# A change to a kernel

A Trainium2 kernel in raw Bass. Each change is traced through the code before it is run; then its result is given, and at the end why.

## The inputs

From the reference program:

~~~python
D_MODEL = 1024
BATCH = 1
SEQ = 512
DEPTH = 1
HG_WIDTH = D_MODEL // 2
HG_HEAD_DIM = 128
HG_HEADS = HG_WIDTH // HG_HEAD_DIM
ML_WIDTH = D_MODEL - HG_WIDTH
ML_V_DIM = 128
ML_HEADS = ML_WIDTH // ML_V_DIM
ML_QK_DIM = ML_V_DIM // 2
D_MIX = HG_WIDTH + ML_WIDTH
CONV_WIDTH = 4
D_FF = 2816
CHUNK = 64
EPS = 1e-6
SPLIT_SIZES = (HG_WIDTH, HG_WIDTH, HG_WIDTH, HG_WIDTH,
               ML_HEADS * ML_QK_DIM, ML_HEADS * ML_QK_DIM,
               ML_WIDTH, ML_WIDTH,
               ML_HEADS, ML_HEADS)
D_IN = 4 * HG_WIDTH + 2 * ML_HEADS * ML_QK_DIM + 2 * ML_WIDTH + 2 * ML_HEADS
DEPTH_2 = 2
MEM_LEN = 256
SGU_BLOCK = 128
A_GROUPS = 4
A_WIDTH = D_MODEL // 2
A_GROUP_DIM = A_WIDTH // A_GROUPS
POOL_WINDOWS = (2, 4, 8, 16)
B_WIDTH = D_MODEL // 2
B_GROUP_DIM = B_WIDTH // len(POOL_WINDOWS)
C_WIDTH = D_MODEL
CONV_K = 3
XATTN_HEADS = 4
XATTN_HEAD_DIM = D_MODEL // XATTN_HEADS
D_FF_2 = ((8 * D_MODEL // 3 + 127) // 128) * 128
FFN_CONV_K = 3
LN_EPS = 1e-5
def setup_inputs(seed=0):
    out = dict(first_inputs(seed))
    for name, value in second_inputs(seed + 1).items():
        if name != "x":
            out[name + "_2"] = value
    return out
def setup_inputs(seed=0):
    import zlib
    import numpy as np
    out = dict(_drawn_inputs(seed))
    spreads = {}
    factors = {'conv_b': 4.13,
     'sgu_ln_g_2': 6.784,
     'sgu_ln_b_2': 24.619,
     'sgu_b_2': 3.022,
     'ffn_conv_b_2': 8.0,
     'pool_scale_2': 3.492}
    for name, (base, spread) in spreads.items():
        noise = np.random.default_rng([zlib.crc32(name.encode()), seed]).standard_normal(out[name].shape)
        drawn = base * np.exp(spread * noise) if base else spread * noise
        out[name] = __import__('jax').numpy.asarray(drawn.astype(out[name].dtype))
    for name, factor in factors.items():
        out[name] = (out[name] * factor).astype(out[name].dtype)
    return out
~~~

## The kernel

This version passes the check below. Parts that the changes do not touch are left out, as marked.

~~~python
import concourse.bass as bass
from concourse import mybir
from contextlib import ExitStack
P = 128
T = 512
D = 1024
KD = D // P
FF = 2816
KF = FF // P
MEM = 256
NT = T // P
HEADS = 4
CHUNK = 128
FULL = 16 * P
LEVELS = (64, 32, 16, 8, 4, 2, 1)
ALPHA = (2 * 2) ** 0.25
SLOTS = 4
# ... lines 18 to 23 stand in the diff
SEVENS = {f: range(FIRST[f], 12 if f == "c" else SEVEN1) for f in ORDER}
NTH_SEVEN = {fu: n for n, fu in enumerate((f, u) for f in ORDER for u in SEVENS[f])}
PHASES = [("up0", KF), ("down0", KF // 2), ("mixin", 14), ("mixout", 4), ("up1", KF), ("down1", KF // 2),
          ("ab", 6), ("about", 4), ("kv0", 8), ("q0", 4), ("wo0", 4), ("up2", KF), ("down2", KF // 2),
          ("cin", 12), ("cout", 4), ("kv1", 8), ("q1", 4), ("wo1", 4), ("up3", KF), ("down3", KF // 2)]
OUTS = ["down0", "mixout", "down1", "about", "wo0", "down2", "cout", "wo1", "down3"]
U0, UNITS, IN0, USED0, _u, _in, _used = {}, {}, {}, {}, 0, 0, 0
for _name, _n in PHASES:
    U0[_name], UNITS[_name] = _u, _n
    _u += _n
    if _name in OUTS:
        USED0[_name] = _used
        _used += _n - 1
    else:
        IN0[_name] = _in
        _in += _n
N_UNITS = _u
Y0 = {n: NT * i for i, n in enumerate(OUTS)}
TURN0 = {n: NT * i for i, n in enumerate(["start"] + OUTS)}
RMS_FIRST = {n: NT * i for i, n in enumerate(["down0", "mixout", "down1"])}
RMS_SECOND = {n: NT * i for i, n in enumerate(["start", "down0", "mixout"])}
LN0 = {n: NT * i for i, n in enumerate(["about", "wo0", "down2", "cout", "wo1", "down3"])}
ROWS = ["down0", "mixout", "down1", "about", "wo0", "down2", "cout", "wo1", "down3"]
VECTORS = [("conv_w", 16), ("conv_b", 4), ("ffn_conv_w_2", 2 * 3 * KF), ("ffn_conv_b_2", 2 * KF), ("c_conv_w_2", 24),
           ("pool_scale_2", 4), ("hgrn_norm", 4), ("mlstm_norm", 4)]
VCOL, _c = {}, 0
for _name, _n in VECTORS:
    VCOL[_name] = _c
    _c += _n
N_VEC = _c
GEN = {n: KD * i for i, n in enumerate(["mixout", "about", "wo0", "cout", "wo1"])}
def build(nc, a):
    f32, f32r, u32 = mybir.dt.float32, mybir.dt.float32r, mybir.dt.uint32
    ACT, ALU, AX = mybir.ActivationFunctionType, mybir.AluOpType, mybir.AxisListType
    V, S, G = nc.vector, nc.scalar, nc.gpsimd
    ctx = ExitStack()
    with ctx:
        KB = 1024
        BASE = 1152
        X0 = 107 * KB
        slab = ctx.enter_context(nc.sbuf_tensor("slab", [P, 57040], f32))
        def at(name, shape, dt, off):
            return nc.alloc_sbuf_tensor_at(name, shape, dt, offset=BASE + int(off))
        x = at("x", [P, NT, D], f32, X0)
        a_hi = at("a_hi", [P, KD, T], f32r, X0 + 16 * KB)
        a_lo = at("a_lo", [P, KD, T], f32r, X0 + 32 * KB)
        s_hi = at("s_hi", [P, KD, T], f32r, X0 + 16 * KB + 64)
        s_lo = at("s_lo", [P, KD, T], f32r, X0 + 32 * KB + 64)
        u_hi = at("u_hi", [P, KD, T], f32r, X0 + 16 * KB + 192)
        u_lo = at("u_lo", [P, KD, T], f32r, X0 + 32 * KB + 192)
        raw = at("raw", [P, SLOTS, FULL], f32, X0 + 48 * KB + 512)
        w_lo = at("w_lo", [P, SLOTS, FULL], f32r, X0 + 48 * KB + 512)
        w_hi = at("w_hi", [P, SLOTS, FULL], f32r, X0 + 80 * KB + 512)
        C0 = X0 + 112 * KB + 512
        ident = at("ident", [P, P], f32, C0)
        ones = at("ones", [P, P], f32, C0 + 512)
        vec = at("vec", [P, N_VEC], f32, C0 + 1024)
        C1 = C0 + 1024 + (N_VEC * 4 + 31) // 32 * 32
        small = at("small", [P, 8], f32, C1)
        eps6, eps5, one, primed, eps24 = (small[:, n:n + 1] for n in range(5))
        stat = at("stat", [P, NT, 8], f32, C1 + 32)
        bnl = at("bnl", [P, NT, 12], f32, C1 + 160)
        tri = at("tri", [P, 2, P], f32, C1 + 352)
        A0 = 0
        def arena(name, shape, dt, kb):
            return at(name, shape, dt, A0 + kb * KB)
        h32 = arena("h32", [P, KF, T], f32, 0)
        gate_t = [arena(f"gate_t{n}", [P, T], f32, kb) for n, kb in enumerate((44, 48))]
        gate_f = arena("gate_f", [P, T], f32, 46)
        QT = KD // 2 * (T // 2)
        QS = KD // 2 * P
        t_hi = arena("t_hi", [P, 4, KD // 2, T // 2], f32r, 50.1875)
        t_raw = arena("t_raw", [P, 4, KD // 2, T // 2], f32, 66.1875)
        t_lo = arena("t_lo", [P, 4, KD // 2, T // 2], f32r, 66.1875)
        s23_raw = arena("s23_raw", [P, 2, 2 * QS], f32, 82.5)
        s23_lo = arena("s23_lo", [P, 2, 2 * QS], f32r, 82.5)
        s23_hi = arena("s23_hi", [P, 2, 2 * QS], f32r, 90.5)
        s4_raw = arena("s4_raw", [P, 2, QS], f32, 98.5)
        s4_lo = arena("s4_lo", [P, 2, QS], f32r, 98.5)
        s4_hi = arena("s4_hi", [P, 2, QS], f32r, 102.5)
# ... lines 104 to 187 left out
        bank = ctx.enter_context(nc.psum_tensor("bank", [P, 8, T], f32))
# ... lines 189 to 264 left out
        def unit_used(g):
            name = max((n for n, _ in PHASES if U0[n] <= g), key=U0.get)
# ... lines 267 to 272 left out
        def freed(name, u):
            kind, n = name.rstrip("0123"), int(name[-1]) if name[-1].isdigit() else 0
            if kind == "up":
                return ffn_banks, KF * n + u + 1
            if kind == "mixin":
# ... lines 278 to 286 left out
            if kind == "ab":
                return (SIG["pool_in"], SIG["sgu_v"], SIG["sgu_u"])[u // 2], u % 2 + 1
            if kind == "kv":
# ... lines 290 to 348 left out
        def high_of(gen):
            return u_hi if gen in UP_GEN.values() else s_hi if gen in ("down0", "down1") else a_hi
# ... lines 351 to 360 left out
        def _(sp):
# ... lines 362 to 442 left out
        def _(gp):
            def low_odd(gen, src, hi=a_hi, lo=a_lo):
# ... lines 445 to 450 left out
                gp.wait_ge(first_sum, j + 1)
                at = list(SEVENS[f]).index(u)
                if at >= 2:
                    gp.wait_ge(gemm_done, gemm_at(NAME[f], SEVENS[f][at - 2], 0))
                G.tensor_tensor(s2, w[:, 2 * QS:3 * QS], w[:, 0:QS], ALU.subtract).then_inc(second_sum, 1)
                gp.wait_ge(second_sum, j + 1)
                G.tensor_tensor(s4, w[:, QS:2 * QS], s2, ALU.subtract).then_inc(rest_sums, 1)
            def token_sums(f):
                for i, (n, low, op) in enumerate(((0, (0, 0), ALU.subtract), (2, (0, 1), ALU.subtract), (3, (1, 0), ALU.add))):
                    gp.wait_ge(t_step, 3 * TH[f] + i + 1)
                    G.tensor_tensor(t_raw[:, n, :, :], t_raw[:, n, :, :], block_b(u_lo, *low), op).then_inc(t_sum, 1)
            def up(f):
                token_sums(f)
                for u in SEVENS[f]:
                    rest_weight_sums(f, u)
            up(0)
            for l, hs in enumerate(LEVELS):
                if l == 0:
                    gp.wait_ge(SIG["cum_decay"], 1)
                elif l == 1:
                    gp.wait_ge(SIG["keys_decayed"], 1)
                elif l == 2:
                    gp.wait_ge(SIG["state_add_mm"], 1)
                else:
                    gp.wait_ge(SIG["level_scores_mm"], l - 1)
                g, d = blocks(Gc, hs), blocks(lev[l % 3], hs)
                mid = g[:, :, 0, hs - 1:hs].broadcast_to([P, HEADS * T // (2 * hs), hs])
                G.tensor_tensor(d[:, :, 1, :], g[:, :, 1, :], mid, ALU.subtract)
                G.tensor_tensor(d[:, :, 0, :], mid, g[:, :, 0, :], ALU.subtract).then_inc(SIG["level_diff"], 1)
            gp.wait_ge(SIG["q_decay"], 1)
            gp.wait_ge(SIG["hgrn_input"], 6)
            G.tensor_tensor(q_dec[:, :, :], q_dec[:, :, :], q_fm[:, :, :], ALU.mult).then_inc(SIG["q_decayed"], 1)
            low_odd("mixout", lambda k: hgate[:, k, :] if k < HEADS else mgate[:, k - HEADS, :], m_hi, m_lo)
            up(1)
            low_odd("about", lambda k: ug[:, k, :] if k < 4 else pool[1][:, k - 4, PAD:PAD + T])
            low_odd("wo0", lambda k: o32[:, k % 2, :], o_hi, o_lo)
            up(2)
            up("c")
            low_odd("cout", lambda k: yc[:, k, :], y_hi, y_lo)
            low_odd("wo1", lambda k: o32[:, k % 2, :], o_hi, o_lo)
            up(3)
        @block.tensor
        def _(pe):
            mm = nc.tensor.matmul
            def parts_of(name):
                hi, lo = (u_hi, u_lo) if name in NAME.values() else (s_hi, s_lo) if name in ("mixin", "ab") else (a_hi, a_lo)
                return (w_hi, hi), (w_lo, hi), (w_hi, lo)
            def bank_wait(name, u):
                if u >= 2:
                    pe.wait_ge(*freed(name, u - 2))
            def feature_tile(name, u, m, cols, b=None):
                s = (U0[name] + u) % SLOTS
                b = 2 * (u % 2) if b is None else b
                parts = parts_of(name)
                for k in range(KD):
                    for j, (w, act_in) in enumerate(parts):
                        c0 = (m * KD + k) * P
                        last = mm(bank[:, b + m, cols], w[:, s, c0:c0 + P], act_in[:, k, cols],
                                  start=(k == 0 and j == 0), stop=(k == KD - 1 and j == 2))
                return last
            def feature_units(name, first, last):
                for u in range(first, last):
                    pe.wait_ge(w_split, U0[name] + u + 1)
                    bank_wait(name, u)
                    for m in range(2):
                        feature_tile(name, u, m, slice(0, T)).then_inc(gemm_done, 1)
            def product(b, weights, c0, moving, first):
                (w, low), (m_high, m_low) = weights, moving
                for k in range(KD // 2):
                    for i, (st, mv) in enumerate(((w, m_high), (low, m_high), (w, m_low))):
                        done = mm(bank[:, b, 0:256], st[:, c0 + k * P:c0 + k * P + P], mv[:, k, :],
                                  start=(first and k == 0 and i == 0), stop=(k == KD // 2 - 1 and i == 2), skip_group_check=True)
                return done
            def b_block(k, n):
                return block_b(u_hi, k, n), block_b(u_lo, k, n)
            def t_block(n):
                return t_hi[:, n - 1, :, :], t_lo[:, n - 1, :, :]
            def fourth_product(f, u):
                s, b = (U0[NAME[f]] + u) % SLOTS, up_bank(f, u)
                if u == FIRST[f]:
# ... lines 531 to 536 stand in the diff
                w = w_hi[:, s, :], w_lo[:, s, :]
                s23 = s23_hi[:, j % 2, :], s23_lo[:, j % 2, :]
                s4 = s4_hi[:, j % 2, :], s4_lo[:, j % 2, :]
                run_starts = first_of_run(f, u)
                pe.wait_ge(w_split, U0[name] + u + 1)
# ... lines 542 to 547 stand in the diff
                product(b + 1, w, 2 * QS, t_block(1), True).then_inc(product_done, 1)
                if run_starts:
                    product(b + 2, w, QS, b_block(1, 0), True).then_inc(product_done, 1)
                else:
                    fourth_product(f, u - 1)
                pe.wait_ge(s_split, j + 1)
                if u == FIRST[f]:
                    pe.wait_ge(t_split, 4 * TH[f] + 2)
                pe.wait_ge(*copied_at(f, u, "A11 B11"))
                product(b, s23, 0, t_block(2), False).then_inc(product_done, 1)
                pe.wait_ge(*copied_at(f, u, "S1 T1"))
                product(b + 1, s4, 0, b_block(1, 1), False).then_inc(product_done, 1)
                if not run_starts:
                    product(b + 2, w, QS, b_block(1, 0), True).then_inc(product_done, 1)
                if u == FIRST[f]:
                    pe.wait_ge(t_split, 4 * TH[f] + 3)
                pe.wait_ge(*copied_at(f, u, "U"))
                product(b, s23, QS, t_block(3), False).then_inc(gemm_done, 1)
            def up_units(f):
                name = NAME[f]
                for u in range(2, UNITS[name]):
                    if is_seven(f, u):
                        seven_unit(f, u)
                        continue
                    pe.wait_ge(w_split, U0[name] + u + 1)
                    bank_wait(name, u)
                    if u == 3:
                        pe.wait_ge(t2_sum, TH[f] + 1)
                    for m in range(2):
                        feature_tile(name, u, m, slice(0, T), up_bank(f, u)).then_inc(gemm_done, 1)
            def head_units(name, gen):
                early, late = slice(0, T // 2), slice(T // 2, T)
                pe.wait_ge(a_lo_tok, TURN0[gen] + 2)
                if gen == "start":
                    pe.wait_ge(half_split, 1)
                    feature_tile(name, 0, 0, early)
                    pe.wait_ge(w_split, 1)
                else:
                    pe.wait_ge(w_split, U0[name] + 1)
                    feature_tile(name, 0, 0, early)
                feature_tile(name, 0, 1, early)
                turn(gen, 2)
                pe.wait_ge(w_split, U0[name] + 2)
                feature_tile(name, 1, 0, early)
                turn(gen, 3)
                feature_tile(name, 1, 1, early)
                pe.wait_ge(a_lo_tok, TURN0[gen] + NT)
                for u in range(2):
                    for m in range(2):
                        feature_tile(name, u, m, late).then_inc(gemm_done, 1)
            def token_tile(name, u, t):
                s, b = (U0[name] + u) % SLOTS, 2 * (u % 2) + t // 2
                c0 = (t % 2) * 256
                for k in range(KD):
                    for j, (w, act_in) in enumerate(parts_of(name)):
                        last = mm(bank[:, b, c0:c0 + 256], act_in[:, k, tok(t)], w[:, s, k * 256:k * 256 + 256],
                                  start=(k == 0 and j == 0), stop=(k == KD - 1 and j == 2))
                return last
            def token_units(name, first, last):
                for u in range(first, last):
                    pe.wait_ge(w_split, U0[name] + u + 1)
                    bank_wait(name, u)
                    for m in range(2):
                        token_tile(name, u, 2 * m)
                        token_tile(name, u, 2 * m + 1).then_inc(gemm_done, 1)
            def turn(gen, t):
                src = x if gen not in RMS_SECOND else xn
                row = t if gen not in RMS_SECOND else t % 2
                b = turn_bank(gen, t)
                pe.wait_ge(x_tok, TURN0[gen] + t + 1)
                if gen in ("about", "cout"):
                    pe.wait_ge(y_taken, Y0[gen] + NT)
                    if t >= 2:
                        pe.wait_ge(a_lo_tok, TURN0[gen] + t - 1)
                for k in range(KD):
                    last = nc.tensor.transpose(pair(b)[:, k, :], src[:, row, k * P:(k + 1) * P], ident[:, :])
                last.then_inc(turned, 1)
            def rows_part(name, u, t, acts, k_of, first, last):
                s = (U0[name] + u) % SLOTS
                hi, lo = acts
                for r in range(2):
                    k = k_of(u) + r
                    for n in range(2):
                        c0 = r * D + n * T
                        for j, (w, act_in) in enumerate(((w_hi, hi), (w_lo, hi), (w_hi, lo))):
                            done = mm(bank[:, 2 * t + n, :], act_in[:, k, tok(t)], w[:, s, c0:c0 + T],
# ... lines 634 to 665 left out
            def last_tile(name):
                n, t = UNITS[name], NT - 1
                for half in range(2):
                    for u in range(n - 3, n):
                        s = (U0[name] + u) % SLOTS
                        for r in range(2):
                            for j, (w, act_in) in enumerate(((w_hi, h_hi), (w_lo, h_hi), (w_hi, h_lo))):
                                c0 = r * D + half * T
                                last = mm(bank[:, 2 * t + half, :], act_in[:, 2 * (u % SLOTS) + r, tok(t)], w[:, s, c0:c0 + T],
                                          start=False, stop=(u == n - 1 and r == 1 and j == 2))
                    last.then_inc(half_done if half == 0 else y_done, 1)
            def mix_out(name):
                def k_of(u):
                    return (2 * u + HEADS) % KD if name == "about" else 2 * u
                def part(u, t):
                    acts = (y_hi, y_lo) if name == "cout" else (a_hi, a_lo)
# ... lines 682 to 710 left out
            def warm(n):
                for _ in range(n):
                    mm(bank[:, 4, 0:P], ones[:, :], ones[:, :], start=True, stop=True)
# ... lines 714 to 722 left out
            def mlstm_rows():
                pe.wait_ge(SIG["gate_w_lo"], 1)
                pe.wait_ge(*freed("mixin", 6))
                for k in range(KD):
                    for j, (w, act_in) in enumerate(((wg_hi, s_hi), (wg_hi, s_lo), (wg_lo, s_hi))):
                        last = mm(bank[:, 0, :], w[:, k, :], act_in[:, k, :],
# ... lines 729 to 741 left out
            def mlstm_scores(h):
# ... lines 743 to 751 left out
                mm(bank[:, 4, :], sel[:, h, :], row_nm[:, :], start=True, stop=True).then_inc(SIG["mlstm_m_mm"], 1)
                for s in (0, 1, 3, 2):
# ... lines 754 to 756 left out
                    mm(bank[:, b, c0:c0 + T - s * P], k[:, s * P:(s + 1) * P], q[:, s * P:T],
                       start=True, stop=True).then_inc(SIG["mlstm_scores_mm"], 1)
            def mlstm_values(h):
# ... lines 760 to 762 left out
                for n in range(NT):
                    c0 = (n % 2) * (P + 1)
                    for s in range(n + 1):
                        last = mm(bank[:, 5 + n // 2, c0:c0 + P + 1], mp[:, s * T + n * P:s * T + (n + 1) * P],
# ... lines 767 to 773 left out
            def cum_decays():
                pe.wait_ge(SIG["logf_ready"], 1)
                for h in range(HEADS):
                    for n in range(NT):
                        last = mm(bank[:, 4 + h, n * P:(n + 1) * P], logf[:, n, h * P:(h + 1) * P], tri[:, 0, :],
                                  start=True, stop=True)
                last.then_inc(SIG["cum_decay_mm"], 1)
            def rest_decays():
                pe.wait_ge(SIG["cum_decay"], 1)
                for n in range(NT):
                    last = mm(bank[:, 4 + n, :], tri[:, 1, :], logf[:, n, :], start=True, stop=True)
# ... lines 785 to 793 left out
            def state_adds():
# ... lines 795 to 797 left out
                for n in range(NT - 1):
                    for h in range(HEADS):
                        last = mm(bank[:, 4 + n, h * P:(h + 1) * P], kdec[:, n, h * P:(h + 1) * P],
                                  v_tm[:, n, h * P:(h + 1) * P], start=True, stop=True)
                last.then_inc(SIG["state_add_mm"], 1)
            def level_scores(l):
                if l == 0:
                    pe.wait_ge(SIG["hgrn_input"], 6)
                    pe.wait_ge(SIG["states_ready"], 1)
                    for h in range(HEADS):
                        for n in range(NT):
                            last = mm(bank[:, 4 + h, tok(n)], k_fm[:, h, tok(n)], q_fm[:, h, tok(n)],
                                      start=True, stop=True)
                else:
                    pe.wait_ge(SIG["level_ready"], l)
                    pe.wait_ge(SIG["scores_taken"], max(l - 1, 1))
                    for h in range(HEADS):
                        for n in range(NT):
                            both = lev[(l - 1) % 3][:, h, tok(n)]
                            later = both.rearrange("p (b two c) -> p b two c", two=2, c=LEVELS[l - 1])[:, :, 1, :]
                            last = mm(level_bank(l)[:, h * NT + n, :], both, later, start=True, stop=True)
                last.then_inc(SIG["level_scores_mm"], 1)
            def hgrn_out():
                pe.wait_ge(SIG["scores_taken"], len(LEVELS) + 1)
                pe.wait_ge(SIG["q_decayed"], 1)
                for n in range(NT):
                    for h in range(HEADS):
                        c0 = n * P
                        last = mm(bank[:, 4 + n, h * P:(h + 1) * P], scores[:, h, c0:c0 + P],
                                  v_tm[:, n, h * P:(h + 1) * P], start=True, stop=(n == 0))
                        if n:
                            last = mm(bank[:, 4 + n, h * P:(h + 1) * P], q_dec[:, h, c0:c0 + P],
# ... lines 830 to 940 left out
            def memory_unit(phase, u):
# ... lines 942 to 948 left out
                for m in range(2):
                    for k in range(KD):
                        for j, (w, src) in enumerate(((w_hi, mem_hi), (w_hi, mem_lo), (w_lo, mem_hi))):
# ... lines 952 to 956 left out
                            last = mm(bank[:, b + m, 0:MEM], *ops,
                                      start=(k == 0 and j == 0), stop=(k == KD - 1 and j == 2))
                    last.then_inc(gemm_done, 1)
            def attention(layer):
                qn, wn = f"q{layer}", f"wo{layer}"
                a0 = 4 * layer
                def queries(u, m):
# ... lines 964 to 967 left out
                    elif m == 0:
                        pe.wait_ge(*freed(f"kv{layer}", 6))
                    feature_tile(qn, u, m, slice(0, T), 0).then_inc(gemm_done, 1)
                def scores_of(h):
# ... lines 972 to 975 left out
                    elif h >= 2:
                        pe.wait_ge(SIG["attn_o32"], a0 + h - 1)
                    for t in range(NT):
                        for d in range(2):
                            for i, (q, k) in enumerate(((q_hi, k_hi), (q_lo, k_hi), (q_hi, k_lo))):
                                last = mm(bank[:, b + t // 2, (t % 2) * MEM:(t % 2) * MEM + MEM],
# ... lines 982 to 993 left out
                def values_of(h):
                    b = 2 + 2 * (h % 2)
                    pe.wait_ge(SIG["probs_low"], a0 + h + 1)
                    for d in range(2):
                        for m in range(2):
                            for i, (v, p) in enumerate(((v_hi, p_hi), (v_lo, p_hi), (v_hi, p_lo))):
                                last = mm(bank[:, b + d, :], v[:, m, (2 * h + d) * P:(2 * h + d + 1) * P],
                                          p[:, h % 2, m, :], start=(m == 0 and i == 0), stop=(m == 1 and i == 2))
                    last.then_inc(SIG["attn_out_mm"], 1)
                def part(u, t):
# ... lines 1004 to 1010 left out
                    elif u == 0 and t < 3:
# ... lines 1012 to 1051 left out
            def ab_pool():
                for g in range(4):
                    pe.wait_ge(SIG["pooled"], g + 1)
                    mm(bank[:, 4 + g, :], pool_w[:, g, :], pool[2][:, g, PAD:PAD + T],
                       start=True, stop=True).then_inc(SIG["pool_mm"], 1)
            def ab_spatial():
                pe.wait_ge(SIG["sgu_v_ready"], 1)
                for g in range(4):
                    pe.wait_ge(SIG["ab_yb"], g + 1)
                    for n in range(NT):
                        last = mm(bank[:, 4 + g, n * P:(n + 1) * P], gv[:, n, g * P:(g + 1) * P],
# ... lines 1063 to 1067 left out
            for k in range(KD):
                last = mm(pair(6)[:, k, :], ones[:, :], diag0[:, k, :], start=True, stop=True)
# ... lines 1070 to 1103 left out
        def _(act):
# ... lines 1105 to 1110 left out
            def split_upto(g):
                for u in range(split_to[0], min(g + 1, N_UNITS)):
# ... lines 1113 to 1115 left out
                    S.activation(w_hi[:, u % SLOTS, :], raw[:, u % SLOTS, :], ACT.Copy).then_inc(w_hi_done, 1)
# ... lines 1117 to 1288 left out
            S.activation(w_hi[:, 0, 0:FULL // 2], raw[:, 0, 0:FULL // 2], ACT.Copy).then_inc(half_hi, 1)
# ... lines 1290 to 1292 left out
            S.activation(w_hi[:, 0, FULL // 2:FULL], raw[:, 0, FULL // 2:FULL], ACT.Copy).then_inc(w_hi_done, 1)
# ... lines 1294 to 1320 left out
            def hgrn_input(u):
# ... lines 1322 to 1324 left out
                elif u < 4:
# ... lines 1326 to 1501 left out
            for k in (4, 5, 6, 7, 0, 1, 2, 3):
                act.wait_ge(*((SIG["ab_ya"], k + 1) if k < 4 else (SIG["ab_yb"], k - 3)))
                src = ug[:, k, :] if k < 4 else pool[1][:, k - 4, PAD:PAD + T]
                S.activation(a_hi[:, k, :], src, ACT.Copy).then_inc(a_hi_k, 1)
# ... lines 1506 to 1609 left out
        def _(dve):
# ... lines 1611 to 1616 left out
            def split_upto(g):
                for u in range(split_to[0], min(g + 1, N_UNITS)):
# ... lines 1619 to 1622 left out
                    V.tensor_tensor(w_lo[:, u % SLOTS, :], raw[:, u % SLOTS, :], w_hi[:, u % SLOTS, :],
                                    ALU.subtract).then_inc(w_split, 1)
                    split_to[0] = u + 1
            def wide(t):
# ... lines 1627 to 1629 left out
            def add_rms(name, t):
                dve.wait_ge(rms_first, RMS_FIRST[name] + t + 1)
                link(V.reciprocal(stat[:, t, 1:2], stat[:, t, 0:1]))
                V.scalar_tensor_tensor(res[:, t % 2, :], wide(t), stat[:, t, 1:2], rows_ab[:, 0, :],
# ... lines 1634 to 1637 left out
            def norm_rms(name, t):
# ... lines 1639 to 1642 left out
                V.scalar_tensor_tensor(xn[:, t % 2, :], x[:, t, :], stat[:, t, 3:4],
                                       wide(3) if name == "start" else rows_ab[:, 1, :],
                                       ALU.mult, ALU.mult).then_inc(x_tok, 1)
            def take_sum(name, t):
                dve.wait_ge(y_done, Y0[name] + t + 1)
                V.scalar_tensor_tensor(x[:, t, :], x[:, t, :], ALPHA, wide(t), ALU.mult, ALU.add).then_inc(y_taken, 1)
# ... lines 1649 to 1686 left out
            def token_sums(f, which):
# ... lines 1688 to 1691 left out
                def b(k, n):
                    return tiles(block_b(u_hi, k, n)), tiles(block_b(u_lo, k, n))
# ... lines 1694 to 1697 left out
                elif which == 2:
# ... lines 1699 to 1748 left out
            def up(f):
# ... lines 1750 to 1755 left out
                for n in range(KF):
# ... lines 1757 to 1765 left out
                    elif is_seven(f, n):
# ... lines 1767 to 1806 left out
                    elif n + 1 == FIRST[f]:
                        low_tokens(f, (3,))
                    elif is_seven(f, n + 3):
# ... lines 1810 to 1869 left out
            def low_parts(gen, srcs, ks, hi=a_hi, lo=a_lo):
# ... lines 1871 to 1918 left out
            V.memset(ones[:, :], 1.0)
# ... lines 1920 to 1931 left out
            V.tensor_tensor(w_lo[:, 0, 0:FULL // 2], raw[:, 0, 0:FULL // 2], w_hi[:, 0, 0:FULL // 2],
# ... lines 1933 to 1936 left out
            V.tensor_tensor(w_lo[:, 0, FULL // 2:FULL], raw[:, 0, FULL // 2:FULL], w_hi[:, 0, FULL // 2:FULL],
# ... lines 1938 to 2174 left out
            for layer in range(2):
                if layer == 1:
# ... lines 2177 to 2180 left out
                    for u in range(12):
# ... lines 2182 to 2190 left out
                        elif is_seven("c", u):
# ... lines 2192 to 2231 left out
                        elif u + 1 == FIRST["c"]:
                            low_tokens("c", (3,))
                        elif is_seven("c", u + 3):
# ... lines 2235 to 2336 left out
def kernel(**inputs):
# ... lines 2338 to 2385 left out
    arrays = {
        "w_full": np.concatenate(full),
        "vectors": np.concatenate([vector(i[n]) for n, _ in VECTORS], axis=1),
# ... lines 2389 to 2406 left out
    aps = {n: nc.dram_tensor(n, v.shape, mybir.dt.from_np(v.dtype), kind="ExternalInput").ap()
           for n, v in arrays.items()}
    aps["out"] = nc.dram_tensor("out", (NT, P, D), mybir.dt.float32, kind="ExternalOutput").ap()
# ... lines 2410 to 2412 left out
~~~

## The check

Each version is built for the chip and then run in the instruction-level simulator with its race detector on. The run must end, and the outputs must be finite and agree with the reference within bounds. A version can fail by a data race, a semaphore race, a deadlock, NaN or inf, wrong values, a read of memory that it has not written, or a refusal by the build. The simulator fills memory that was never written with NaN and refuses most reads of bytes that still belong to an earlier tile.

## Change 1, to the kernel above

~~~diff
--- before.py
+++ after.py
@@ -18,6 +18,10 @@
 FIRST = {0: 3, 1: 3, 2: 3, "c": 4, 3: 3}
 SEVEN1 = KF
 ORDER = (0, 1, 2, "c", 3)
+BETWEEN = {(0, 7): ("wide", 1), (0, 9): ("wide", 2), (0, 11): ("wide", 3), (0, 13): ("wide", 4), (0, 16): ("const", 1),
+           (1, 7): ("const", 1), (1, 10): (240, 1), (1, 13): (248, 1), (1, 16): ("wide", 1), (1, 18): ("weights", 1),
+           (2, 7): ("const", 1), (2, 9): (240, 1), (2, 11): (248, 1), (2, 13): (192, 1), (2, 15): (128, 1), (2, 17): ("weights", 2),
+           (3, 7): ("plain", 1), (3, 10): ("plain", 4), (3, 12): ("wide", 1), (3, 14): ("weights", 1), (3, 17): ("weights", 4)}
 NAME = {0: "up0", 1: "up1", 2: "up2", "c": "cin", 3: "up3"}
 UP_GEN = {0: "start", 1: "mixout", 2: "wo0", "c": "down2", 3: "wo1"}
 TH = {f: n for n, f in enumerate(ORDER)}
@@ -531,6 +535,19 @@
                     pe.wait_ge(t_split, 4 * TH[f] + 4)
                 pe.wait_ge(*c22_at(f, u))
                 product(b, (w_hi[:, s, :], w_lo[:, s, :]), 3 * QS, t_block(4), False).then_inc(gemm_done, 1)
+            def between(f, u, s, b):
+                kind, n = BETWEEN.get((f, u), ("", 0))
+                for _ in range(n if isinstance(kind, str) else 1):
+                    if kind == "const":
+                        mm(bank[:, b, 0:P], ones[:, :], ones[:, :], start=True, stop=True, skip_group_check=True)
+                    elif kind == "wide":
+                        mm(bank[:, b, :], w_hi[:, s, 0:P], u_hi[:, 0, :], start=True, stop=True, skip_group_check=True)
+                    elif kind == "plain":
+                        mm(bank[:, b, :], w_hi[:, s, 0:P], a_hi[:, 3, :], start=True, stop=True, skip_group_check=True)
+                    elif kind == "weights":
+                        mm(bank[:, b, :], u_hi[:, 0, 0:P], w_hi[:, s, 0:T], start=True, stop=True, skip_group_check=True)
+                if isinstance(kind, int):
+                    mm(bank[:, b, 0:kind], w_hi[:, s, 0:P], u_hi[:, 0, 0:kind], start=True, stop=True, skip_group_check=True)
             def seven_unit(f, u):
                 name = NAME[f]
                 j, s, b = NTH_SEVEN[f, u], (U0[name] + u) % SLOTS, up_bank(f, u)
@@ -542,6 +559,7 @@
                 bank_wait(name, u)
                 if u == FIRST[f]:
                     pe.wait_ge(t2_sum, TH[f] + 1)
+                between(f, u, s, b + 3)
                 product(b, w, 0, b_block(0, 0), True).then_inc(product_done, 1)
                 if u == FIRST[f]:
                     pe.wait_ge(t_split, 4 * TH[f] + 1)
~~~

### Trace

1. The hunks in order.
 - Hunk 1 adds the module table `BETWEEN`, keyed `(f, u)`. It holds 21 entries for f = 0, 1, 2, 3, with u from 7 to 18.
 - Hunk 2 adds `between(f, u, s, b)` on the tensor queue. It issues matmuls into `bank[:, b, ...]` and reads `ones`, `w_hi[:, s, ...]`, `u_hi[:, 0, ...]` and `a_hi[:, 3, :]`. It has no wait and no increment.
 - Hunk 3 adds the call `between(f, u, s, b + 3)` in `seven_unit`, after `bank_wait` and the `t2_sum` wait and before the first product.

2. Control flow of the table.
 - For a missing key, `kind, n = "", 0`: the loop runs `range(0)` and `isinstance("", int)` is false, so nothing is issued.
 - For (0, 7), `"wide", 1` gives one matmul; for (0, 13) it gives four.
 - For (1, 10), `kind = 240`: the loop runs once, no branch matches, and the last `if` issues one matmul of 240 columns.
 - The keys reach `seven_unit` because `SEVENS[f]` is `range(3, 22)` for f in 0..3. Unit 18 is inside it, and `"c"` has no entry.
 - `BETWEEN`, `ones`, `u_hi`, `a_hi` and `w_hi` are all in scope. The parameter `b` shadows nothing that matters.

3. Operand shapes and types.
 - "const": `ones` [128,128] f32 on both sides into 128 columns, the form that `warm` issues.
 - "wide": stationary `w_hi[:, s, 0:128]` with moving `u_hi[:, 0, :]` of 512, both f32r; output is 512 fp32 = 2048 bytes = one bank.
 - "weights": stationary `u_hi[:, 0, 0:128]`, moving `w_hi[:, s, 0:512]`; the slot holds FULL = 2048, so this is in range.
 - Integer kinds: 240, 248, 192 and 128 columns, all at most 512.
 - The Trainium skill's PSUM page limits one matmul output to one bank, and each of these fits. The tensor engine reads SBUF and writes PSUM throughout, and no f32/f32r mix occurs inside one matmul.

4. Is `w_hi[:, s]` ready and still held? Before the call stands `pe.wait_ge(w_split, U0[name] + u + 1)`. `w_split` is incremented by the DVE subtraction that reads the same `w_hi` slot, so the ACT write precedes it. For f = 0, u = 7: U0 = 0, threshold 8, slot 3. The slot's release cannot be earlier than the unit's later products, since `product(b, w, 0, ...)` reads the same `w_hi` slot afterwards. Matmuls start and complete in program order, so those completions cover the fillers. Closed.

5. Is `u_hi[:, 0, :]` complete? The head units read all k with `early` and `late` columns. `pe.wait_ge(a_lo_tok, TURN0[gen] + NT)` precedes `late`, and `parts_of` returns `u_hi, u_lo` for the names in `NAME`. Units 0 and 1 therefore already read these bytes on the same queue. Likely nobody overwrites them while up runs: `b_block(0, 0)` and `b_block(1, 0)` read parts of `u_hi` at every seven unit to u = 21, and the last filler sits at 18. Closed.

6. "plain" in phase 3 names `a_hi`, while the phase's activations are written under `u_hi`. Are the bytes written?
 - `a_hi` starts at X0 + 16 KiB and `u_hi` 192 bytes later.
 - `a_hi[:, 3, :]` covers bytes 6144 to 8191 from X0 + 16 KiB, which is `u_hi` bytes 5952 to 7999: the last 192 bytes of k = 2, then 1856 bytes of k = 3.
 - All of it lies within the 16 KiB of `u_hi` that the head units have read under the wait of step 5. An `a_hi[:, 0, :]` read would have included 192 bytes in front of `u_hi`; index 3 avoids that.
 - The dtype is f32r in both views, and these are fixed-address tensors rather than pool tiles. The product is meaningless, but finite.

7. Where does the result go, and does anyone want that bank? Within a seven unit the printed products use `b`, `b + 1` and `b + 2`, columns 0:256, and `fourth_product(f, u)` uses `b = up_bank(f, u)`. Feature tiles use `b` and `b + 1`. No printed line in the seven path touches `b + 3`. The body of `up_bank` is left out. If sets begin at 0 and 4, the filler lands in banks 3 and 7, which no printed product from unit 2 on uses. If sets were three apart (0 and 3), b = 0 would put the filler in the previous unit's main bank, where the fourth product of u - 1 is still to be accumulated, and `start=True` would clear it. Eight banks with a two-deep rotation permit 0 and 4; the printed lines do not decide it.

8. With banks 3 and 7, who used them earlier and is that ordered?
 - Bank 3 took head unit 1, m = 1 (`2 * (u % 2) + m` = 3). From u = 2 on, `bank_wait(name, u)` waits for `freed(name, u - 2)`, with `ffn_banks` at `KF * n + u + 1` in up phases. At u = 7 the threshold is KF·n + 6, beyond the KF·n + 2 that unit 1 needs on a cumulative count. Reader done.
 - Bank 7 held `wide(3)` for the start gain. `norm_rms` reads it and then increments `x_tok`, which `turn` waits for before its transposes. In later phases `add_rms` or `take_sum` for t = 3 reads banks 6 and 7; `x_tok` for that tile follows the residual sum, and `turn(gen, 3)` waits for it.
 - The reads that form `u_hi` and `u_lo` from the transposed banks finish before `a_lo_tok` reaches NT, which the head waits for, and the `t2_sum` wait at `u == FIRST[f]` covers those of DVE's `token_sums`.
 All are well before u = 7.

9. Does the later use of bank 3 or 7 see leftovers? The following down phase writes `bank[:, 2 * t + n, :]`. Its start flag is in lines left out, but that first write lands on banks 3 and 7 that already carry bits from earlier matmuls, so the group has to clear them itself. The filler only leaves data and set bits, as head unit 1 does in bank 3. On the same queue, write follows write in order.

10. `has_written` effects: the skill's zero region is the one bank containing the output, over the quadrants written. With start in `b + 3`, banks `b` to `b + 2` keep their bits, so the unfinished sum of unit u - 1 (in the other set) is safe under the 0/4 layout. Four repeated "wide" matmuls overwrite one another on one engine with full 128-row tiles, so the row-tile collision does not arise.

11. Semaphores: no filler increments `gemm_done` or `product_done`, so the counts behind `copied_at`, `c22_at` and `gemm_at` stay as they were. There is no new wait, hence no new cycle. Delaying the first product moves only time; it releases nothing early.

12. Weighing: operands, waits and bytes all close. The riskiest new access is the write to `bank[:, b + 3]`. It closes on the products naming only `b` to `b + 2` and on `bank_wait`, with the unseen `up_bank` as the remaining doubt; a bad spacing there would show as a race or wrong sums. The forecast is a pass.

Verdict before the run: it passes the check (chance of passing: 86 in 100).

### Result

The version read memory that it had not written, or went out of bounds.

~~~text
RuntimeError: Attempt to read data for sbuf tensor a_hi_50 (id: 8) accessed memory that's potentially conflicting with
  - u_hi_54 (line 70, 
~~~

## Trying a fix

The message refuses a read through `a_hi` (`a_hi_50`, id 8) because it conflicts with `u_hi` (`u_hi_54`). Its line 70 is the `return nc.alloc_sbuf_tensor_at(...)` inside `at`, the allocation of `u_hi`; the rest is cut. The only new read of `a_hi` is the "plain" branch of `between`, first reached at key (3, 7). Phase "up3" keeps its activations in `u_hi`, 192 bytes above `a_hi`, so `a_hi[:, 3, :]` covers `u_hi` bytes 5952 to 7999. Step 6 recounts those bytes but accepts them because they are written and finite; they now belong to the other tensor, and the check refuses such a read. A repair must name the tensor that holds the phase's activations. Changing the operand keeps both "plain" entries and all five matmuls; no other branch names `a_hi`.

~~~diff
--- before.py
+++ after.py
@@ -544,5 +544,5 @@
                         mm(bank[:, b, :], w_hi[:, s, 0:P], u_hi[:, 0, :], start=True, stop=True, skip_group_check=True)
                     elif kind == "plain":
-                        mm(bank[:, b, :], w_hi[:, s, 0:P], a_hi[:, 3, :], start=True, stop=True, skip_group_check=True)
+                        mm(bank[:, b, :], w_hi[:, s, 0:P], u_hi[:, 3, :], start=True, stop=True, skip_group_check=True)
                     elif kind == "weights":
                         mm(bank[:, b, :], u_hi[:, 0, 0:P], w_hi[:, s, 0:T], start=True, stop=True, skip_group_check=True)
~~~

`u_hi[:, 3, :]` has the shape and dtype of the old operand, and the head units of "up3" have read all of it on the same queue. No instruction, wait or count changes. Phases 0 to 2 likely ran before the refused read, which speaks for the other kinds. What remains is the "wide" and "weights" fillers of phase 3 and the write to `bank[:, b + 3]`, whose `up_bank` body is left out. A pass is expected. Chance of passing: 93 in 100.

The patched version passed the check.

The run confirms the cause: one changed operand clears the refusal, and the fillers of phase 3 and their writes to `b + 3` also pass. It does not show where sets of banks begin, since `up_bank` is left out; the patched version was not run on a chip. The patch removes the misnamed read and gives up nothing: all five "plain" matmuls stay, with no wait added. Nothing printed uses their product, so on a chip the outputs would likely be the same with either operand; in that sense the patch only quiets the check. The forecast's "No instruction, wait or count changes" is too wide, as those five instructions get a new moving operand. Its "A repair must name the tensor that holds the phase's activations" is too strict: another operand of fitting shape and dtype, read under the name that holds its bytes, would also remove the misnamed read. No other printed filler names `a_hi`.

## Why change 1 failed

The rule is the check's own: it refuses most reads of bytes that belong to one tensor under the name of another, this matmul's operand included, even when they are written and the read is ordered. Before the change, `parts_of` kept to it by returning `u_hi, u_lo` for every name in `NAME`.

A chip would likely be unharmed (not run): the bytes are finite and ordered before the read, and no printed product of a seven unit names the filler's bank; `up_bank` is not printed.

The trace in hindsight. Step 6 went wrong. It computed the overlap correctly, then closed with "The product is meaningless, but finite" and "these are fixed-address tensors rather than pool tiles". That assumed that ownership is not tracked for tensors placed by `alloc_sbuf_tensor_at`. The check's text makes no exemption for such tensors, and `high_of` and `parts_of`, which choose a name per phase, showed which tensor holds the bytes during "up3".

Step 12's "operands, waits and bytes all close" falls with it, and so does its ranking of the write to `bank[:, b + 3]` as the riskiest new access: the `a_hi` read was. Step 8's bank 7 argument rests partly on `wide` and `turn_bank`, whose bodies are left out, and on `norm_rms`, which is only partly printed; it is not the fault. Step 7's doubt about `up_bank` was no fault either: the patched version issues the same writes to `b + 3` and passes.

To carry over. When an added matmul reads a buffer that shares its address with others under different names, check which name wrote those bytes in that phase; initialised, ordered bytes do not satisfy this check if they were written under another name.
